# A change to a kernel

A Trainium2 kernel in Tile. Each change is traced through the code before it is run; then its result is given, and at the end why.

## The inputs

From the reference program:

~~~python
D_MODEL = 1024
BATCH = 1
SEQ = 2048
DEPTH = 1
DEC_BATCH = 1
DEC_SEQ = 64
PAST_LEN = 512
CHUNK = 64
D_PLE = 256
D_A = 1024
CONV_W = 3
H_B = 8
K_B = 128
V_B = 128
D_B = H_B * V_B
SPLIT_SIZES = (D_A, D_A, D_A, D_A, H_B * K_B, H_B * K_B, D_B, D_B, D_MODEL, D_MODEL)
N_IN = 4 * D_A + 2 * H_B * K_B + 2 * D_B + 2 * D_MODEL
EPS = 1e-6
QK_SCALE = K_B ** -0.5
kernel_name = 'hybrid_shortconv_hgrn2_stream_step'
_drawn_inputs = setup_inputs
def setup_inputs(seed: int = 0) -> dict:
    key = jax.random.key(seed)
    ks = jax.random.split(key, 20)
    nrm = jax.random.normal
    f32 = jnp.float32
    return {
        'x_prompt': nrm(ks[0], (BATCH, SEQ, D_MODEL), f32),
        'x_sample': nrm(ks[1], (DEC_BATCH, DEC_SEQ, D_MODEL), f32),
        'state_conv': nrm(ks[2], (DEPTH, DEC_BATCH, CONV_W - 1, D_A), f32),
        'state_hgrn': 0.5 * nrm(ks[3], (DEPTH, DEC_BATCH, H_B, K_B, V_B), f32),
        'p_prompt': nrm(ks[4], (DEPTH, BATCH, SEQ, D_PLE), f32),
        'p_sample': nrm(ks[5], (DEPTH, DEC_BATCH, DEC_SEQ, D_PLE), f32),
        'w_in': nrm(ks[6], (DEPTH, D_MODEL, N_IN), f32) * D_MODEL ** -0.5,
        'conv_w': nrm(ks[7], (DEPTH, CONV_W, D_A), f32) * CONV_W ** -0.5,
        'lb_raw': 0.1 * nrm(ks[8], (DEPTH + 1, H_B * K_B), f32),
        'g_pre': 1.0 + 0.05 * nrm(ks[9], (DEPTH, D_MODEL), f32),
        'g_onorm': 1.0 + 0.05 * nrm(ks[10], (DEPTH, D_B), f32),
        'w_a_out': nrm(ks[11], (DEPTH, D_A, D_MODEL), f32) * D_A ** -0.5,
        'w_b_out': nrm(ks[12], (DEPTH, D_B, D_MODEL), f32) * D_B ** -0.5,
        'w_o': nrm(ks[13], (DEPTH, D_MODEL, D_MODEL), f32) * D_MODEL ** -0.5,
        'g_post': 1.0 + 0.05 * nrm(ks[14], (DEPTH, D_MODEL), f32),
        'g_ple': 1.0 + 0.05 * nrm(ks[15], (DEPTH, D_MODEL), f32),
        'w_ple_gate': nrm(ks[16], (DEPTH, D_MODEL, D_MODEL), f32) * D_MODEL ** -0.5,
        'w_ple_proj': nrm(ks[17], (DEPTH, D_PLE, D_MODEL), f32) * D_PLE ** -0.5,
    }
def setup_inputs(seed=0):
    import zlib
    import numpy as np
    out = dict(_drawn_inputs(seed))
    spreads = {}
    factors = {'g_ple': 8.0}
    for name, (base, spread) in spreads.items():
        noise = np.random.default_rng([zlib.crc32(name.encode()), seed]).standard_normal(out[name].shape)
        drawn = base * np.exp(spread * noise) if base else spread * noise
        out[name] = __import__('jax').numpy.asarray(drawn.astype(out[name].dtype))
    for name, factor in factors.items():
        out[name] = (out[name] * factor).astype(out[name].dtype)
    return out
~~~

## The kernel

This version passes the check below. Parts that the changes do not touch are left out, as marked.

~~~python
from contextlib import ExitStack, nullcontext
from functools import partial
from itertools import zip_longest
import concourse.bass as bass
import concourse.tile as tile
from concourse import mybir
from concourse.masks import make_identity
from concourse._compat import with_exitstack
F32 = mybir.dt.float32
F32R = mybir.dt.float32r
I32 = mybir.dt.int32
AF = mybir.ActivationFunctionType
ALU = mybir.AluOpType
PSUM = bass.MemoryType.PSUM
DRAM = bass.MemoryType.DRAM
P = 128
D = 1024
KB = D // P
KH = KB // 2
NH = 8
CH = 64
SEQ = 2048
DEC = 64
TOK = SEQ + DEC
PLE = 256
EPS = 1e-6
# ... lines 27 to 37 stand in the diff
STEPS_AT += (36, 37, 40, 41, 42, 43, 49, 53)
STEPS_AT += (57, 58, 65, 67, 68, 69, 70, 76)
# ... lines 40 to 49 stand in the diff
                    groups.append(dict(off=o, len=min(2 * CH, b - o), sample=sample, first=t0 + o == 0, end=o + 2 * CH >= b))
# ... lines 51 to 58 stand in the diff
    ("c", "S3", "T3", True, False),
    ("d", "S1", "T1", True, False),
# ... lines 61 to 83 left out
):
    nc = tc.nc
    V, A, G, T, SP = nc.vector, nc.scalar, nc.gpsimd, nc.tensor, nc.sync
    blocks = plan()
    NPART = max(len(b["parts"]) for b in blocks)
    const = ctx.enter_context(tc.tile_pool(name="const", bufs=1))
    wp = ctx.enter_context(tc.tile_pool(name="wp", bufs=4))
    ring = ctx.enter_context(tc.tile_pool(name="ring", bufs=RING))
    small = ctx.enter_context(tc.tile_pool(name="small", bufs=4))
    dram = ctx.enter_context(tc.tile_pool(name="dram", bufs=1, space=DRAM))
    psg = ctx.enter_context(tc.tile_pool(name="psg", bufs=5, space=PSUM))
    psa = ctx.enter_context(tc.tile_pool(name="psa", bufs=3, space=PSUM))
    uid = [0]
# ... lines 97 to 113 stand in the diff
    V.memset(ones, 1.0)
    mhalf = const.tile([P, 1], F32, tag="mhalf", name="mhalf")
    V.memset(mhalf, -0.5)
    vec = const.tile([P, 9, KB], F32, tag="vec", name="vec")
# ... lines 118 to 126 stand in the diff
    lb0, lb1 = vec[:, 7, :], vec[:, 8, :]
    hist_p = const.tile([P, KB, 2], F32, tag="histp", name="hist_p")
# ... lines 129 to 132 left out
    def constants():
# ... lines 134 to 154 left out
        V.tensor_tensor(lb, lb, tmp, ALU.mult)
        V.tensor_scalar(omlb, lb, -1.0, 1.0, ALU.mult, ALU.add)
        V.tensor_scalar(nomlb, lb, 1.0, -1.0, ALU.mult, ALU.add)
# ... lines 158 to 164 stand in the diff
        raw = wp.tile([P, 4, P], F32, tag="raw", name=nm("raw"), bufs=5)
        SP.dma_start(raw, src)
        return raw
# ... lines 168 to 172 left out
        return wp.tile([P, 4, P], F32R, tag="lo", name=nm("lo"))
    def sum_tile(dt=F32):
        return wp.tile([P, 4, P], dt, tag="s", name=nm("s"), bufs=3)
    def split_w(raw, key=None, queue=SP):
        hi = wp.tile([P, 4, P], F32R, tag="hi", name=nm("hi"), bufs=5)
# ... lines 178 to 182 left out
        lo = wp.tile([P, 4, P], F32R, tag="lo", name=nm("lo"))
# ... lines 184 to 189 left out
        parts = []
# ... lines 191 to 196 left out
    last, hooks, copies, adds = [None], [], [None], [None]
# ... lines 198 to 219 left out
        for i, _ in enumerate(gen):
# ... lines 221 to 233 left out
        queue = SP if first else G
# ... lines 235 to 270 left out
        nxt = load(*groups[0])
# ... lines 272 to 291 left out
                yield
# ... lines 293 to 302 stand in the diff
                add = partial(T.matmul, ps[bank], skip_group_check=not start)
                add(hi[:, k, :], xhi, start=start and k == 0, stop=False)
                add(hi[:, k, :], xlo, start=False, stop=False)
# ... lines 306 to 310 left out
        for n, (bank, _, _, _, stop) in enumerate(PRODUCTS):
# ... lines 312 to 318 stand in the diff
                if n == 2 and mid is not None:
                    mid(copied.ins)
# ... lines 321 to 325 left out
            elif n == 5:
                sink(1, 0, u2, ps["c"])
                adds[0] = V.tensor_tensor(got[1], got[1], got[2], ALU.add).ins
                sink(1, 1, u2, got[1])
            elif n == 6:
# ... lines 331 to 341 stand in the diff
        if y is None:
            A.copy(dst, x)
        else:
            V.tensor_tensor(dst, x, y, ALU.add)
    def plain_group(i1, i2, hs, sink, raws=None, between=None):
        w, ps = {}, {}
        def split_of(c, h):
            key = ((i1, i2)[c], h)
            raw = raws[c, h] if raws else load_raw(w_blk[key])
# ... lines 351 to 355 left out
        def add(c, ks):
# ... lines 357 to 365 stand in the diff
        if between:
# ... lines 367 to 373 left out
        for c in range(2):
            if not between:
                with placed():
                    add(c, range(KB))
# ... lines 378 to 391 stand in the diff
            return narrow(t)
        return narrow(dict(B11=b11, B21=b21, T3=b12, T4=b21, T1=b11, B22=b22)[name])
    def in_turn(stages, operand):
        todo = [(st, n) for st in stages for n in range(7)]
# ... lines 396 to 400 left out
        for i, (st, n) in enumerate(todo):
            if n == 0:
                st["mid"], st["bank"] = [], {}
            xs = made.pop(i)
            for g in range(KH):
                i1, i2 = st["idx"] + g, st["idx"] + KH + g
                with tc.high_priority():
# ... lines 408 to 414 stand in the diff
                    xhi, xlo = xs[k]
                    add(hi[:, k, :], xhi, start=start and k == 0, stop=False)
                    add(hi[:, k, :], xlo, start=False, stop=False)
                    last[0] = add(lo[:, k, :], xhi, start=False, stop=k == KH - 1).ins
# ... lines 419 to 425 stand in the diff
                if n == 1:
                    st["sink"](g, 0, 0, ps, None)
                elif n == 2:
                    adds[0] = V.tensor_tensor(u2, u2, ps, ALU.add).ins
                elif n == 3:
                    with tc.high_priority():
                        copies[0] = A.copy(p7, ps).ins
# ... lines 433 to 439 stand in the diff
                    st["sink"](g, 1, 1, u2, p7)
                elif n == 6:
                    st["sink"](g, 0, 1, u2, ps)
# ... lines 443 to 446 left out
    def mm3(ps, w, act, k, c, ks=range(KB)):
        hi, lo = w[k // 4]
        xhi, xlo = act[k]
        T.matmul(ps, hi[:, k % 4, :], xhi[:, c], start=k == ks[0], stop=False)
        T.matmul(ps, hi[:, k % 4, :], xlo[:, c], start=False, stop=False)
        last[0] = T.matmul(ps, lo[:, k % 4, :], xhi[:, c], start=False, stop=k == ks[-1]).ins
    def cols_of(s):
        return slice(s["off"], s["off"] + s["n"])
    def gemm(idx, act, segs, anew=False):
# ... lines 456 to 462 stand in the diff
            hook()
# ... lines 464 to 470 stand in the diff
                for row, w in zip(pss, ws):
                    for ps, s in zip(row, segs):
# ... lines 473 to 479 left out
    def tiles_of(n):
        return [(i, min(i * P, n - P)) for i in range((n + P - 1) // P)]
    def rstd_of(ms_ap, out_ap, scale, start=0):
        scaled = V.tensor_scalar(out_ap, ms_ap, scale, EPS, ALU.mult, ALU.add).ins
        shape = [out_ap.shape[0], out_ap.shape[1]]
        G.tensor_tensor(out_ap, out_ap, mhalf[start : start + shape[0], :].to_broadcast(shape), ALU.pow)
        return scaled
    def cols_tile(n):
        return small.tile([P, (n + P - 1) // P], F32, tag=f"cols{n}", name=nm("cols"))
    def spread(cols, n):
        pb = ps_attn()
        with placed():
# ... lines 492 to 501 stand in the diff
        cols = cols_tile(n)
        with placed():
            for i, o in tiles_of(n):
                T.matmul(pc[:, i : i + 1], acc[:, o : o + P], ones, start=True, stop=True)
        rstd_of(pc[:, : cols.shape[1]], cols, 1.0 / D)
        return cols
    def col_rstds(accs, n):
        nt = len(tiles_of(n))
        cols = small.tile([P, nt * len(accs)], F32, tag=f"colsum{len(accs)}", name=nm("colsum"))
        parts = [cols[:, i * nt : (i + 1) * nt] for i in range(len(accs))]
        for acc, part in zip(accs, parts):
# ... lines 513 to 519 left out
    def rms(acc, out, segs, copy=A.copy):
        cols = col_rstds([acc[:, cols_of(sg)] for sg in segs], segs[0]["n"])
        yield
        for sg, col in zip(segs, cols):
            copy(out[:, cols_of(sg)], spread(col, sg["n"]))
        yield
    def sum_squares(j, src, acc, n):
# ... lines 527 to 542 stand in the diff
            for cols, o, i in todo[n : n + 2]:
                xts = [rt(512), rt(512)]
                for q, xt in enumerate(xts):
                    G.dma_start(xt, x_tok[o : o + P, q * 512 : q * 512 + 512])
                nxt.append((cols, i, xts))
            for cols, i, xts in now:
# ... lines 549 to 553 left out
                rstd_of(sc[:, 0:1], cols[:, i : i + 1], 1.0 / D)
            yield
    def sums_of(hc, pair):
# ... lines 557 to 563 stand in the diff
        V.tensor_tensor(half(t, 1), b21, half(t, 0), ALU.subtract)
        return s, t
    def split_sums(hc, s, t):
# ... lines 567 to 581 stand in the diff
            pair = asked
            for x, k in zip(pair, (i, i + KH)):
# ... lines 584 to 590 stand in the diff
            yield
            V.tensor_tensor(half(t, 0), b22, half(s, 0), ALU.subtract)
            V.tensor_tensor(half(t, 1), b21, half(t, 0), ALU.subtract)
            yield
            for sums_, lower, upper in ((s, "T1", "T3"), (t, "T2", "T4")):
                hi, lo = split_rt(sums_)
                hc[lower].append((half(hi, 0), half(lo, 0)))
                hc[upper].append((half(hi, 1), half(lo, 1)))
                yield
            hi, lo = split_rt(pair[1])
            hc["B21"].append((half(hi, 0), half(lo, 0)))
            hc["B22"].append((half(hi, 1), half(lo, 1)))
            yield
            if i + 1 < KH:
                asked = [load(i + 1), load(i + 1 + KH)]
            yield
    summed = []
    def first_operands(hc, rs, xs, hs):
        ends, added = [], []
        for k in range(KB):
# ... lines 611 to 621 stand in the diff
                hc["B21"].append(hs[k][0])
                hc["B22"].append(hs[k][1])
# ... lines 624 to 632 left out
    def gate_sink(outs):
        def sink(c, h, x, y):
# ... lines 635 to 638 left out
            else:
                into(half(outs[1], h), x, y)
                if h == 1:
                    A.activation(outs[1], outs[1], AF.Sigmoid)
# ... lines 643 to 654 stand in the diff
    def path_a(bl, hc, a, first, extra, ready=None):
        for j in range(KB):
            next(extra, None)
# ... lines 658 to 673 stand in the diff
                    into(half(ct, h), x, y)
# ... lines 675 to 681 left out
            for (o, ln, _), q, hist in zip(bl["runs"], pos, hists):
                d = conv[:, o : o + ln]
                A.mul(d, u[:, q : q + ln], cw[0][:, j : j + 1])
# ... lines 685 to 691 stand in the diff
                else:
                    A.activation(half(z, h), whole(x, y), AF.Silu)
            if j == KB - 1 and ready is not None:
# ... lines 695 to 698 left out
            a.append(split_rt(conv) if first else conv)
    def chunks(t):
        return t.rearrange("p (c t) -> p c t", t=CH)
# ... lines 702 to 708 stand in the diff
            else:
                into(half(qe, h), x, y)
        if hs and hd == 0:
# ... lines 712 to 726 stand in the diff
                A.activation(eq, lg, AF.Exp)
                exps = A.activation(lg, lg, AF.Exp, scale=-1.0).ins
# ... lines 729 to 732 left out
            for g in bl["groups"]:
                if g["sample"]:
# ... lines 735 to 751 stand in the diff
            V.scalar_tensor_tensor(qe, qe, QK_SCALE, eq, ALU.mult, ALU.mult)
            V.tensor_tensor(chunks(qx), chunks(qe), f.unsqueeze(2).to_broadcast([P, nch, CH]), ALU.mult)
# ... lines 754 to 761 left out
        return dict(eq=eq, f=f, ka=ka, kb=kb, qe=qe, qx=qx, vt=vt, z=z, last=bl["last"], carry=None)
    def cols3(t, nt):
        return t[:, : nt * P].rearrange("p (g c) -> p g c", c=P)
    def head_attn(ip, gs, d, hd):
        nt, ln = len(gs), gs[0]["len"]
        o0, n = gs[0]["off"], nt * ln
        qe, z, att = d["qe"], d["z"], atts[ip]
# ... lines 769 to 775 left out
                return small.tile([P, 1, P], F32, tag="one", name=nm("one"), bufs=5)
# ... lines 777 to 783 left out
        with placed():
            for i, g in enumerate(gs):
                T.transpose(p_k[:, i * P : i * P + P], cols(d["kb"], g), ident)
            for i, g in enumerate(gs):
                T.transpose(p_v[:, i * P : i * P + P], cols(d["vt"], g), ident)
# ... lines 789 to 798 stand in the diff
        with placed():
            for i, g in enumerate(gs):
                o = g["off"]
                if not single and i % 2 == 0:
                    m = min(2, nt - i)
                    T.matmul(firsts(p_a, i * P, m), d["ka"][:, o // 2 : o // 2 + P], firsts(qe, o, m), start=True, stop=True)
                T.matmul(p_a[:, i * P + CH : i * P + P], cols(d["kb"], g), qe[:, o + ln - CH : o + ln], start=True, stop=True)
        pa3 = cols3(p_a, nt)
# ... lines 807 to 813 stand in the diff
        yield
        p_u = ps_attn()
# ... lines 816 to 870 left out
    def path_b(bl, hc, first, kept, fills, hs, extra):
        def step_of(gen, extra):
            next(gen)
# ... lines 874 to 880 stand in the diff
        for hd in range(NH):
            d = head_prep(bl, hc, hd, first, hs)
# ... lines 883 to 886 left out
            wait = 3 if first and hd == 0 else 0
            for i, before in enumerate((wait, 0, wait, 1)):
                hooks.extend([None] * before)
# ... lines 890 to 898 stand in the diff
            if held is not None:
                hi, lo = held[j]
            else:
                raw = wp.tile([P, 4, P], F32, tag="raw", name=nm("raw"), bufs=5)[:, :2, :]
                SP.dma_start(raw, w_ple[j])
                with tc.high_priority():
                    hi = wp.tile([P, 4, P], F32R, tag="hi", name=nm("hi"), bufs=5)[:, :2, :]
# ... lines 906 to 914 stand in the diff
                    last[0] = T.matmul(pp, lo[:, k, :], xhi[:, c], start=False, stop=k == 1).ins
                with tc.high_priority():
                    if shared and j < 4 and s is bl["segs"][1]:
                        V.tensor_copy(t[:, c], pp)
                    else:
                        copied = copies[0] = A.copy(t[:, c], pp).ins
# ... lines 921 to 927 stand in the diff
                    SP.dma_start(lows["p", j], lo.bitcast(F32))
            with behind_all((copied,) if hooks else ()):
# ... lines 930 to 936 stand in the diff
        return t
    def merge(bl, a, kept, extra, ops, ready):
        segs = bl["segs"]
        ob, m, mg, loaded = [], [], [], {}
# ... lines 941 to 945 left out
        for j, pss in enumerate(gemms(W_A, a, segs)):
# ... lines 947 to 959 left out
        for j, pss in enumerate(gemms(W_B, ob, segs)):
# ... lines 961 to 996 left out
    def out_in_turn(mg, xo, acc):
        xo.extend([None] * KB)
        begun = set()
# ... lines 1000 to 1022 stand in the diff
        copy = V.tensor_copy if bl["last"] else A.copy
        yield from rms(acc, rs, segs, copy)
# ... lines 1025 to 1031 left out
            yield
        yield from rms(acc2, rs2, segs, copy)
# ... lines 1034 to 1049 stand in the diff
    def final_gate(bl, segs, h2, kept, queue=G):
        def fetch(j):
            return [reload(kept[kind, j]) for kind in "xp"] if j < KB else None
        nxt = fetch(0)
# ... lines 1054 to 1070 stand in the diff
            for hi, lo in h2[-KH:]:
                split(lo.bitcast(F32), hi, lo)
            yield
    def gate_in_turn(bl, h2, xo, kept):
# ... lines 1075 to 1086 stand in the diff
            with behind_all(m for m in copies + adds if m is not None):
                for gen, n in todo:
                    run(gen, n)
# ... lines 1090 to 1095 stand in the diff
    with tc.high_priority():
        ph0 = load_p(blocks[0], SP)
        raws = [rt(4 * P).rearrange("p (j k c) -> p j k c", j=2, c=P) for _ in range(KH)]
        raws = [raw[:, j] for raw in raws for j in range(2)]
        xs, w1 = [], {}
        def ask_ple(*js):
            for j in js:
# ... lines 1103 to 1110 stand in the diff
        ask_ple(0, 1)
        ask_x(2)
# ... lines 1113 to 1122 left out
        def held_split(j):
            both = rt(4 * P, F32R).rearrange("p (h k c) -> p h k c", h=2, c=P)
# ... lines 1125 to 1139 stand in the diff
        return ends
    for n, ks in enumerate(((0,), (1, 2), (3, 4), (5,), (6,), (7,))):
# ... lines 1142 to 1144 left out
        with placed():
            run(first_ple, 1)
# ... lines 1147 to 1158 stand in the diff
    ops = first_operands(hc, rs, xs, hs)
    second_ple = ple(blocks[1], ph, kepts[1], held)
    with behind_all(done):
        run(ops, 2)
    def next_k():
# ... lines 1164 to 1170 stand in the diff
    run(second_ple)
    run(ops)
    constants()
    fills = gates(blocks[0], hc, kepts[0], True)
    for bi, bl in enumerate(blocks):
        first, kept = bi == 0, kepts[bi]
        segs = bl["segs"]
# ... lines 1178 to 1182 left out
        nxt = None if bl["last"] else blocks[bi + 1]
        cols, a_first = [], []
# ... lines 1185 to 1200 left out
        if first:
            next(sums_ahead)
# ... lines 1203 to 1209 stand in the diff
                counts[at] += 1
            spread_out((ops, counts))
        if first:
            rows1 = []
            mg = merge(bl, a, kept, sums_ahead, ops, lambda ts: rows1.extend(narrow(half(t, 0)) for t in ts))
# ... lines 1215 to 1240 left out
        if nxt:
# ... lines 1242 to 1246 left out
            if first:
                run(final_gate(bl, segs, h2, kept))
        else:
# ... lines 1250 to 1256 stand in the diff
            assert not hooks
            first_rows = [narrow(half(t, 0)) for t in h2[:KH]]
# ... lines 1259 to 1261 left out
def kernel(**inputs):
# ... lines 1263 to 1277 left out
    arrays = dict(
        x_tok=x,
        x_fm=x.T,
        p_fm=p.T,
# ... lines 1282 to 1284 left out
        hist0=i["state_conv"][0, 0].reshape(2, KB, P).transpose(2, 1, 0),
        s0=i["state_hgrn"][0, 0],
# ... lines 1287 to 1293 stand in the diff
        hybrid_step(tc, **args)
    r = run_bass_kernel_spmd(nc, [arrays], core_ids=[0]).results[0]
    y = np.ascontiguousarray(r["y_fm"].T)
    conv = [np.ascontiguousarray(r[k].transpose(2, 1, 0)).reshape(1, 1, 2, D) for k in ("conv_p", "conv_s")]
    st = [r[k].reshape(1, 1, NH, P, P) for k in ("hgrn_p", "hgrn_s")]
    xp = np.concatenate([y[:CUT], y[CUT + DEC :]], 0).reshape(1, SEQ, D)
    return xp, y[CUT : CUT + DEC].reshape(1, DEC, D), conv[0], st[0], conv[1], st[1]
~~~

## The check

Each version is built for the chip and then run in the instruction-level simulator with its race detector on. The run must end, and the outputs must be finite and agree with the reference within bounds. A version can fail by a data race, a semaphore race, a deadlock, NaN or inf, wrong values, a read of memory that it has not written, or a refusal by the build. The simulator fills memory that was never written with NaN and refuses most reads of bytes that still belong to an earlier tile. Tile gives a tile its slot at its first write; tiles of one tag take their slots in the order in which the code first writes them, while other ready work may be reordered; a deadlock over slots is found when the kernel is built. The race detector takes semaphore waits and drains, with what follows from them, as order. Queue order serves between TensorE's matmuls and transposes, except in the row-tile case below; on another engine it does not order a compute instruction's write after an earlier compute instruction's read, whatever the distance. It also counts as data races, when nothing orders them, two engines on one PSUM bank and 32-partition quadrant, reads included; two matmuls from different row tiles of one tiling mode into one bank and quadrant; and two Pool instructions in which different Q7 cores both read or both write the same 16 partitions, the cores being counted from each operand's start partition. A wait on an engine's compute instruction covers its earlier compute instructions. Most reads of SBUF or PSUM bytes last written under another tensor's name are refused, padding included.

## Change 1, to the kernel above

~~~diff
--- before.py
+++ after.py
@@ -27,11 +27,10 @@
 QK_SCALE = 128 ** -0.5
 VA, BA, CA, ZA, QQ, FF, IV, ZB, GA, GB = range(10)
 W_A, W_B, W_O, W_G = 80, 88, 96, 104
-CUT = 1344
-BN = 704
-HN = BN // 2
-NB = TOK // BN
-RING = 51
+SIZES = (768, 704, 640)
+CUT = 1408
+MAXN = max(SIZES)
+RING = 50
 HALVES = 9
 LEAD = 7
 STEPS_AT = (0, 8, 9, 10, 12, 13, 14, 15, 20)
@@ -40,10 +39,11 @@
 STEPS_AT += (80, 81, 82, 83)
 def plan():
     out = []
-    for t0 in range(0, TOK, BN):
+    for i, n in enumerate(SIZES):
+        t0 = sum(SIZES[:i])
         runs, groups = [], []
         for lo, hi, sample in ((0, CUT, False), (CUT, CUT + DEC, True), (CUT + DEC, TOK, False)):
-            a, b = max(lo, t0) - t0, min(hi, t0 + BN) - t0
+            a, b = max(lo, t0) - t0, min(hi, t0 + n) - t0
             if a < b:
                 runs.append((a, b - a, sample))
                 for o in range(a, b, 2 * CH):
@@ -51,8 +51,8 @@
         npair = sum(g["len"] == 2 * CH for g in groups)
         assert all(g["len"] == 2 * CH for g in groups[:npair])
         parts = [groups[i : min(i + 4, npair)] for i in range(0, npair, 4)] + [[g] for g in groups[npair:]]
-        halves = [dict(t0=t0 + o, off=o, n=HN) for o in (0, HN)]
-        out.append(dict(t0=t0, n=BN, runs=runs, npair=npair, parts=parts, groups=groups, segs=halves, last=t0 + BN == TOK))
+        halves = [dict(t0=t0 + o, off=o, n=n // 2) for o in (0, n // 2)]
+        out.append(dict(t0=t0, n=n, runs=runs, npair=npair, parts=parts, groups=groups, segs=halves, last=t0 + n == TOK))
     return out
 PRODUCTS = (
     ("a", "A11", "B11", True, False),
@@ -97,17 +97,18 @@
     def nm(s):
         uid[0] += 1
         return f"{s}_{uid[0]}"
-    def rt(n=BN, dt=F32):
-        t = ring.tile([P, BN + 4], dt, tag="r", name=nm("r"))
-        return t if n is None else t[:, :n]
-    def hf(n=HN):
-        return ring.tile([P, HN + 32], F32, tag="hf", name=nm("hf"), bufs=HALVES)[:, :n]
+    def rt(n=MAXN + 2, dt=F32):
+        return ring.tile([P, MAXN + 2], dt, tag="r", name=nm("r"))[:, :n]
+    def hf(n):
+        return ring.tile([P, MAXN // 2], F32, tag="hf", name=nm("hf"), bufs=HALVES)[:, :n]
+    def wide(x):
+        return x.shape[1]
     def ps_attn():
         return psa.tile([P, 512], F32, tag="pa", name=nm("pa"))
-    def ps_gemm():
-        return psg.tile([P, 512], F32, tag="pg", name=nm("pg"))[:, :HN]
-    def spill(kind, j):
-        return dram.tile([P, BN], F32, tag=f"{kind}{j}", name=nm(kind), bufs=2)
+    def ps_gemm(n):
+        return psg.tile([P, 512], F32, tag="pg", name=nm("pg"))[:, :n]
+    def spill(kind, j, n):
+        return dram.tile([P, MAXN], F32, tag=f"{kind}{j}", name=nm(kind), bufs=2)[:, :n]
     ident = const.tile([P, P], F32, tag="ident", name="ident")
     make_identity(nc, ident)
     ones = const.tile([P, 1], F32, tag="ones", name="ones")
@@ -118,9 +119,9 @@
     g_pre, g_on, g_post, g_ple = (vec[:, i, :] for i in range(4))
     cw = [vec[:, 4 + i, :] for i in range(3)]
     caus = const.tile([P, 2, P], I32, tag="caus", name="caus")
-    keep = const.tile([P, BN], F32, tag="keep", name="keep")
+    keep = const.tile([P, MAXN], F32, tag="keep", name="keep")
     atts = [
-        const.tile([P, max(len(b["parts"][i]) for b in blocks), P], F32, tag=f"att{i}", name=f"att{i}") for i in range(NPART)
+        const.tile([P, max(len(b["parts"][i]) for b in blocks if i < len(b["parts"])), P], F32, tag=f"att{i}", name=f"att{i}") for i in range(NPART)
     ]
     lbt = const.tile([P, 4, KB], F32, tag="lbt", name="lbt")
     lb, omlb, nomlb, tmp = (lbt[:, i, :] for i in range(4))
@@ -158,7 +159,7 @@
     def split(src, hi, lo):
         return A.copy(hi, src).ins, V.tensor_tensor(lo, src, hi.bitcast(F32), ALU.subtract).ins
     def split_rt(src):
-        hi, lo = rt(dt=F32R), rt(dt=F32R)
+        hi, lo = rt(wide(src), F32R), rt(wide(src), F32R)
         split(src, hi, lo)
         return hi, lo
     def load_raw(src):
@@ -293,10 +294,11 @@
     def sgroup(i1, i2, hc, sink, first, mid=None, by_k=False):
         w = combined(i1, i2, first)
         ps, got = {}, {}
+        hn = wide(hc["B11"][0][0])
         def product(n, ks):
             bank, block, operand, start, _ = PRODUCTS[n]
             if bank not in ps:
-                ps[bank] = ps_gemm()
+                ps[bank] = ps_gemm(hn)
             hi, lo = w[block]
             for k in ks:
                 xhi, xlo = hc[operand][k]
@@ -312,7 +314,7 @@
             if n >= 4 or not by_k:
                 product(n, range(KH))
             if not stop:
-                got[n] = hf()
+                got[n] = hf(hn)
                 with tc.high_priority():
                     copied = A.copy(got[n], ps[bank])
                 copies[0] = copied.ins
@@ -331,11 +333,12 @@
                 sink(0, 1, u2, ps["d"])
             hook()
     def half(t, h):
-        return t[:, h * HN : (h + 1) * HN]
+        n = wide(t) // 2
+        return t[:, h * n : (h + 1) * n]
     def whole(x, y):
         if y is None:
             return x
-        t = hf()
+        t = hf(wide(x))
         V.tensor_tensor(t, x, y, ALU.add)
         return t
     def into(dst, x, y):
@@ -357,9 +360,9 @@
             for k in ks:
                 hi, lo = w[c, k // KH]
                 for h in range(2):
+                    xhi, xlo = hs[k][h]
                     if (c, h) not in ps:
-                        ps[c, h] = ps_gemm()
-                    xhi, xlo = hs[k][h]
+                        ps[c, h] = ps_gemm(wide(xhi))
                     T.matmul(ps[c, h], hi[:, k % KH, :], xhi, start=k == 0, stop=False)
                     T.matmul(ps[c, h], hi[:, k % KH, :], xlo, start=False, stop=False)
                     last[0] = T.matmul(ps[c, h], lo[:, k % KH, :], xhi, start=False, stop=k == KB - 1).ins
@@ -378,14 +381,14 @@
             for h in range(2):
                 sink(c, h, ps[c, h], None)
     def narrow(src):
-        one = rt(dt=F32R)
+        one = rt(2 * wide(src), F32R)
         split(src, half(one, 0), half(one, 1))
         return half(one, 0), half(one, 1)
     def operand_of(raw, name, k):
         (b11, b12), (b21, b22) = ([half(raw[i], h) for h in range(2)] for i in (k, k + KH))
         if name == "T2":
             V.tensor_tensor(b11, b12, b11, ALU.subtract)
-            t = hf()
+            t = hf(wide(b11))
             V.tensor_tensor(t, b22, b11, ALU.subtract)
             V.tensor_tensor(b12, b22, b12, ALU.subtract)
             V.tensor_tensor(b21, b21, t, ALU.subtract)
@@ -408,7 +411,7 @@
                     hi, lo = kept_w(i1, i2, IN_TURN[n][0], IN_TURN[n][0] in st["anew"])
                 start = n in (0, 2, 3, 5)
                 if start:
-                    st["bank"][g] = ps_gemm()
+                    st["bank"][g] = ps_gemm(wide(xs[0][0]))
                 ps = st["bank"][g]
                 add = partial(T.matmul, ps, skip_group_check=not start)
                 for k in range(KH):
@@ -419,7 +422,7 @@
                 if n == 6:
                     prepare(i + 1, g)
                 if n == 0:
-                    st["mid"].append(rt())
+                    st["mid"].append(rt(2 * wide(ps)))
                     with tc.high_priority():
                         copies[0] = A.copy(half(st["mid"][g], 0), ps).ins
                 u2, p7 = half(st["mid"][g], 0), half(st["mid"][g], 1)
@@ -433,7 +436,7 @@
                 elif n == 4:
                     st["sink"](g, 1, 0, u2, ps)
                 elif n == 5:
-                    p5 = hf()
+                    p5 = hf(wide(ps))
                     with tc.high_priority():
                         copies[0] = A.copy(p5, ps).ins
                     adds[0] = V.tensor_tensor(p7, p7, p5, ALU.add).ins
@@ -456,7 +459,7 @@
         w = load_w(idx, anew)
         outs = []
         for s in segs:
-            ps = ps_gemm()
+            ps = ps_gemm(s["n"])
             for k in range(KB):
                 mm3(ps, w, act, k, cols_of(s))
             outs.append(ps)
@@ -464,7 +467,7 @@
         return outs
     def gemm_late(idxs, act, segs, late):
         ws = [load_w(i) for i in idxs]
-        pss = [[ps_gemm() for _ in segs] for _ in idxs]
+        pss = [[ps_gemm(s["n"]) for s in segs] for _ in idxs]
         ks = [k for k in range(KB) if k != late] + [late]
         for part in (ks[:-1], ks[-1:]):
             with placed() if len(part) == 1 else nullcontext():
@@ -492,10 +495,10 @@
             for i, o in tiles_of(n):
                 T.transpose(pb[:, o : o + P], cols[:, i : i + 1].to_broadcast([P, P]), ident)
         return pb[:, :n]
-    def spread_all(cols):
-        rs = rt()
+    def spread_all(cols, n):
+        rs = rt(n)
         for h in range(2):
-            A.copy(half(rs, h), spread(cols[h], HN))
+            A.copy(half(rs, h), spread(cols[h], n // 2))
         return rs
     def col_rstd(acc, n):
         pc = ps_attn()
@@ -527,16 +530,16 @@
         if j == 0:
             A.activation(acc, src, AF.Square)
         else:
-            sq = hf() if n == HN else rt(n)
+            sq = hf(n) if n <= MAXN // 2 else rt(n)
             A.activation(sq, src, AF.Square)
             V.tensor_tensor(acc, acc, sq, ALU.add)
     def load_x(bl, k):
-        t = rt()
-        G.dma_start(t, x_fm[k * P : (k + 1) * P, bl["t0"] : bl["t0"] + BN])
+        t = rt(bl["n"])
+        G.dma_start(t, x_fm[k * P : (k + 1) * P, bl["t0"] : bl["t0"] + bl["n"]])
         return t
     def row_rstd(bl, out):
-        out.extend(cols_tile(HN) for _ in bl["segs"])
-        todo = [(cols, s["t0"] + o, i) for cols, s in zip(out, bl["segs"]) for i, o in tiles_of(HN)]
+        out.extend(cols_tile(s["n"]) for s in bl["segs"])
+        todo = [(cols, s["t0"] + o, i) for cols, s in zip(out, bl["segs"]) for i, o in tiles_of(s["n"])]
         nxt = []
         for n in range(0, len(todo) + 2, 2):
             now, nxt = nxt, []
@@ -557,7 +560,7 @@
         return split_sums(hc, *add_sums(pair))
     def add_sums(pair):
         (b11, b12), (b21, b22) = ([half(x, h) for h in range(2)] for x in pair)
-        s, t = rt(), rt()
+        s, t = rt(wide(pair[0])), rt(wide(pair[0]))
         V.tensor_tensor(half(s, 0), b12, b11, ALU.subtract)
         V.tensor_tensor(half(s, 1), b22, b12, ALU.subtract)
         V.tensor_tensor(half(t, 0), b22, half(s, 0), ALU.subtract)
@@ -567,15 +570,15 @@
         hi, lo = split_rt(s)
         hc["T3"].append((half(hi, 1), half(lo, 1)))
         hc["T1"].append((half(hi, 0), half(lo, 0)))
-        hi, lo = rt(dt=F32R), rt(dt=F32R)
+        hi, lo = rt(wide(t), F32R), rt(wide(t), F32R)
         done = split(t, hi, lo)
         hc["T2"].append((half(hi, 0), half(lo, 0)))
         hc["T4"].append((half(hi, 1), half(lo, 1)))
         return done
     def scaled_x(xk, k, rs):
         return V.scalar_tensor_tensor(xk, xk, g_pre[:, k : k + 1], rs, ALU.mult, ALU.mult)
-    def operands_in_steps(hc, cols, load):
-        rs = spread_all(cols)
+    def operands_in_steps(hc, cols, load, n):
+        rs = spread_all(cols, n)
         asked = [load(0), load(KH)]
         yield
         for i in range(KH):
@@ -584,7 +587,7 @@
                 scaled_x(x, k, rs)
                 yield
             (b11, b12), (b21, b22) = ([half(x, h) for h in range(2)] for x in pair)
-            s, t = rt(), rt()
+            s, t = rt(n), rt(n)
             hc["B11"].append(narrow(b11))
             V.tensor_tensor(half(s, 0), b12, b11, ALU.subtract)
             V.tensor_tensor(half(s, 1), b22, b12, ALU.subtract)
@@ -611,11 +614,11 @@
             with behind_all(ends[k - 2][1:] if k >= 2 else ()):
                 scaled_x(xs[k], k, rs)
             if k < KH:
-                tiles = [rt(dt=F32R) for _ in range(2)]
+                tiles = [rt(wide(xs[k]), F32R) for _ in range(2)]
                 ends.append([split(half(xs[k], h), half(tiles[h], 0), half(tiles[h], 1)) for h in range(2)][-1])
                 hs.append([(half(one, 0), half(one, 1)) for one in tiles])
             else:
-                hi, lo = rt(dt=F32R), rt(dt=F32R)
+                hi, lo = rt(wide(xs[k]), F32R), rt(wide(xs[k]), F32R)
                 ends.append(split(xs[k], hi, lo))
                 hs.append([(half(hi, h), half(lo, h)) for h in range(2)])
                 hc["B11"].append(hs[k - KH][0])
@@ -643,12 +646,12 @@
         return sink
     def keep_gates(kept, kind, j, outs):
         for q, t in enumerate(outs):
-            kept[kind, j + q] = spill(f"g{kind}_", j + q)
+            kept[kind, j + q] = spill(f"g{kind}_", j + q, wide(t))
             G.dma_start(kept[kind, j + q], t)
     def gates(bl, hc, kept, first):
         groups = [(kind, j) for kind in (GA, GB) for j in range(0, KB, 2)]
         for kind, j in groups[: -1 if first else None]:
-            outs = [rt(), rt()]
+            outs = [rt(bl["n"]), rt(bl["n"])]
             sgroup(kind * 8 + j, kind * 8 + j + 1, hc, gate_sink(outs), first, by_k=(kind, j) == groups[0] and not first)
             keep_gates(kept, kind, j, outs)
             yield
@@ -658,16 +661,17 @@
             n = bl["n"]
             pos = [r[0] + 2 * i for i, r in enumerate(bl["runs"])]
             hists = [hist_s if r[2] else hist_p for r in bl["runs"]]
-            ct, u, conv = rt(), rt(None), rt()
+            ct, u, conv = rt(n), rt(), rt(n)
+            hn = n // 2
             for q, hist in zip(pos, hists):
                 G.tensor_copy(u[:, q : q + 2], hist[:, j, :])
             left = {}
             def times_u(h, v):
                 for (o, ln, _), q in zip(bl["runs"], pos):
-                    lo, hi = max(o, h * HN), min(o + ln, (h + 1) * HN)
+                    lo, hi = max(o, h * hn), min(o + ln, (h + 1) * hn)
                     if lo < hi:
                         V.tensor_tensor(
-                            u[:, q + 2 + lo - o : q + 2 + hi - o], v[:, lo - h * HN : hi - h * HN], ct[:, lo:hi], ALU.mult
+                            u[:, q + 2 + lo - o : q + 2 + hi - o], v[:, lo - h * hn : hi - h * hn], ct[:, lo:hi], ALU.mult
                         )
             def sink_u(c, h, x, y):
                 if c == 1:
@@ -685,7 +689,7 @@
                 for w in (1, 2):
                     V.scalar_tensor_tensor(d, u[:, q + w : q + w + ln], cw[w][:, j : j + 1], d, ALU.mult, ALU.add)
                 G.tensor_copy(hist[:, j, :], u[:, q + ln : q + ln + 2])
-            z, b = rt(), rt()
+            z, b = rt(n), rt(n)
             def sink_z(c, h, x, y):
                 if c == 1:
                     into(half(b, h), x, y)
@@ -702,7 +706,9 @@
     def head_prep(bl, hc, hd, first, hs):
         n, npair = bl["n"], bl["npair"]
         nch, np1 = n // CH, npair * P
-        sf, qe = rt(), rt()
+        two_n = npair // 2
+        np2 = two_n * 2 * P
+        sf, qe = rt(n), rt(n)
         def sink_f(c, h, x, y):
             if c == 0:
                 A.activation(half(sf, h), whole(x, y), AF.Sigmoid)
@@ -712,15 +718,18 @@
             plain_group(FF * 8, QQ * 8, hs, sink_f)
         else:
             sgroup(FF * 8 + hd, QQ * 8 + hd, hc, sink_f, first)
-        lg, b, eq = rt(), rt(), rt()
+        lg, b, eq = rt(n), rt(n), rt(n)
         A.activation(lg, sf, AF.Ln, bias=lb[:, hd : hd + 1], scale=omlb[:, hd : hd + 1])
         A.activation(sf, sf, AF.Identity, bias=omlb[:, hd : hd + 1], scale=nomlb[:, hd : hd + 1])
         V.tensor_tensor_scan(b, keep[:, :n], lg, 0.0, ALU.mult, ALU.add)
         ref = chunks(b)[:, :, CH // 2 - 1 : CH // 2]
         V.tensor_tensor(chunks(lg), chunks(b), ref.to_broadcast([P, nch, CH]), ALU.subtract)
-        qc = small.tile([P, 2, BN // CH], F32, tag="qc", name=nm("qc"))
+        qc = small.tile([P, 2, MAXN // CH], F32, tag="qc", name=nm("qc"))
         f, r = qc[:, 0, :nch], qc[:, 1, :nch]
-        ka, kb, qx, vt, z = hf(HN + 32), rt(), rt(), rt(), rt()
+        ka, kb, qx, vt, z = hf(MAXN // 2), rt(n), rt(n), rt(n), rt(n)
+        na = (nch + 1) // 2 * CH
+        if npair % 2 and na < np1 // 2 + CH:
+            G.memset(ka[:, na : np1 // 2 + CH], 0.0)
         def scaled(after):
             with tc.issue_after(after):
                 A.activation(r, ref.rearrange("p c o -> p (c o)"), AF.Exp)
@@ -735,17 +744,20 @@
                     c = g["off"] // CH
                     V.tensor_copy(f[:, c : c + 1], r[:, c : c + 1])
             f2 = f[:, 1 : 2 * npair : 2]
-            ka3 = ka[:, : (nch + 1) // 2 * CH].rearrange("p (g t) -> p g t", t=CH)
-            two = kb[:, : 4 * P].rearrange("p (c q t) -> p c q t", q=4, t=CH)
-            rest = kb[:, 4 * P : np1].rearrange("p (g c t) -> p g c t", c=2, t=CH)[:, :, 0, :]
+            ka3 = ka[:, :na].rearrange("p (g t) -> p g t", t=CH)
+            two = kb[:, :np2].rearrange("p (c q t) -> p c q t", q=4, t=CH)
             def pairs(x, at):
-                return x[:, : 4 * P].rearrange("p (c e h t) -> p c e h t", e=2, h=2, t=CH)[:, :, :, at, :]
+                return x[:, :np2].rearrange("p (c e h t) -> p c e h t", e=2, h=2, t=CH)[:, :, :, at, :]
             V.tensor_tensor(ka3, chunks(sf)[:, 0:nch:2, :], chunks(lg)[:, 0:nch:2, :], ALU.mult)
             V.tensor_tensor(two[:, :, 1:3, :], pairs(sf, 1), pairs(lg, 1), ALU.mult)
-            V.tensor_tensor(kb[:, 4 * P :], sf[:, 4 * P :], lg[:, 4 * P :], ALU.mult)
-            by = f2[:, :4].rearrange("p (c e) -> p c e", e=2).unsqueeze(3).to_broadcast([P, 2, 2, CH])
-            V.tensor_tensor(two[:, :, 0:4:3, :], ka3[:, :4, :].rearrange("p (c e) t -> p c e t", e=2), by, ALU.mult)
-            V.tensor_tensor(rest, ka3[:, 4:npair, :], f2[:, 4:npair].unsqueeze(2).to_broadcast([P, npair - 4, CH]), ALU.mult)
+            if np2 < n:
+                V.tensor_tensor(kb[:, np2:], sf[:, np2:], lg[:, np2:], ALU.mult)
+            by = f2[:, : 2 * two_n].rearrange("p (c e) -> p c e", e=2).unsqueeze(3).to_broadcast([P, two_n, 2, CH])
+            V.tensor_tensor(two[:, :, 0:4:3, :], ka3[:, : 2 * two_n, :].rearrange("p (c e) t -> p c e t", e=2), by, ALU.mult)
+            if npair % 2:
+                V.tensor_tensor(
+                    kb[:, np2 : np2 + CH], ka3[:, npair - 1, :], f2[:, npair - 1 : npair].to_broadcast([P, CH]), ALU.mult
+                )
         def queries():
             f1, f2 = f[:, 0 : 2 * npair : 2], f[:, 1 : 2 * npair : 2]
             V.tensor_tensor(f2, f2, f1, ALU.mult)
@@ -789,10 +801,10 @@
         kt, v = tile3(0), tile3(1)
         A.copy(kt[rows], cols3(p_k, nt)[rows])
         pv3 = cols3(p_v, nt)
-        if nt == 4:
-            A.copy(v[:, 0:4:2, :], pv3[:, 0:4:2, :])
-            A.copy(v[:CH, 1:4:2, :], pv3[CH:, 1:4:2, :])
-            A.copy(v[CH:, 1:4:2, :], pv3[:CH, 1:4:2, :])
+        if nt % 2 == 0:
+            A.copy(v[:, 0:nt:2, :], pv3[:, 0:nt:2, :])
+            A.copy(v[:CH, 1:nt:2, :], pv3[CH:, 1:nt:2, :])
+            A.copy(v[CH:, 1:nt:2, :], pv3[:CH, 1:nt:2, :])
         else:
             A.copy(v[rows], pv3[rows])
         p_a = ps_attn()
@@ -807,7 +819,7 @@
         if single:
             V.copy_predicated(att[CH:, :1, CH:], caus[CH:, :1, CH:], pa3[CH:, :, CH:])
         elif nt == 1:
-            V.copy_predicated(att, caus[:, :1], pa3)
+            V.copy_predicated(att[:, :1], caus[:, :1], pa3)
         else:
             att4, pa4 = (x.rearrange("p (c e) t -> p c e t", e=2) for x in (att[:, :nt], pa3))
             V.copy_predicated(att4, caus.unsqueeze(1).to_broadcast([P, nt // 2, 2, P]), pa4)
@@ -874,7 +886,7 @@
             if extra is not None:
                 piece(extra)
         def keep_z(hd, z):
-            kept["o", hd] = spill("o", hd)
+            kept["o", hd] = spill("o", hd, wide(z))
             G.dma_start(kept["o", hd], z)
         if extra is not None:
             next(extra)
@@ -890,9 +902,10 @@
                 hooks.extend(partial(step_of, g, extra if i == 0 else None) for g in attn)
             hooks.append(partial(keep_z, hd, d["z"]))
     def load_p(bl, queue):
-        raws = [rt(), rt()]
+        n = bl["n"]
+        raws = [rt(n), rt(n)]
         for k, raw in enumerate(raws):
-            queue.dma_start(raw, p_fm[k * P : (k + 1) * P, bl["t0"] : bl["t0"] + BN])
+            queue.dma_start(raw, p_fm[k * P : (k + 1) * P, bl["t0"] : bl["t0"] + n])
         return raws
     def ple(bl, ph, kept, held=None, shared=False):
         for j in range(KB):
@@ -906,9 +919,9 @@
                     lo = low_tile()[:, :2, :]
                     A.copy(hi, raw)
                     SP.dma_start(lo.bitcast(F32), lows["p", j])
-            t = rt()
+            t = rt(bl["n"])
             for s in bl["segs"]:
-                pp, c = ps_attn()[:, :HN], cols_of(s)
+                pp, c = ps_attn()[:, : s["n"]], cols_of(s)
                 for k, (xhi, xlo) in enumerate(ph):
                     T.matmul(pp, hi[:, k, :], xhi[:, c], start=k == 0, stop=False)
                     T.matmul(pp, hi[:, k, :], xlo[:, c], start=False, stop=False)
@@ -921,7 +934,7 @@
             if bl["last"]:
                 kept["p", j] = t
             else:
-                kept["p", j] = spill("p", j)
+                kept["p", j] = spill("p", j, wide(t))
                 G.dma_start(kept["p", j], t)
                 if not shared:
                     lows["p", j] = dram.tile([P, 2, P], F32, tag=f"lop{j}", name=nm("low"), bufs=1)
@@ -930,7 +943,7 @@
                 hook()
             yield
     def reload(d, pace=False):
-        t = rt()
+        t = rt(wide(d))
         dma = G.dma_start(t, d)
         if pace:
             paced(dma)
@@ -1000,23 +1013,23 @@
         def sink(g, c, h, x, y):
             j = g + c * KH
             if not acc:
-                acc.append(rt())
+                acc.append(rt(wide(mg[0])))
             if xo[j] is None:
-                xo[j] = rt()
+                xo[j] = rt(wide(mg[0]))
             v = half(xo[j], h)
             into(v, x, y)
-            sum_squares(int(h in begun), v, half(acc[0], h), HN)
+            sum_squares(int(h in begun), v, half(acc[0], h), wide(v))
             begun.add(h)
         return dict(idx=W_O, raw=mg, sink=sink, anew=())
     def final_norm(bl, segs, xo, acc, h2, kept, raw=False):
-        c = slice(segs[0]["off"], segs[-1]["off"] + HN)
-        n = len(segs) * HN
-        acc2, rs, rs2 = rt(), rt(), rt()
+        c = slice(segs[0]["off"], segs[-1]["off"] + segs[-1]["n"])
+        n = sum(sg["n"] for sg in segs)
+        acc2, rs, rs2 = rt(bl["n"]), rt(bl["n"]), rt(bl["n"])
         xks = []
         def fetch():
             j = len(xks)
             if j < KB:
-                xks.append(rt())
+                xks.append(rt(bl["n"]))
                 G.dma_start(xks[j][:, c], x_fm[j * P : (j + 1) * P, segs[0]["t0"] : segs[0]["t0"] + n])
         for _ in range(3 if bl["last"] else 4):
             fetch()
@@ -1034,16 +1047,16 @@
         for j in range(KB):
             xj = xo[j][:, c]
             if kept is not None:
-                kept["x", j] = spill("x", j)
+                kept["x", j] = spill("x", j, bl["n"])
                 G.dma_start(kept["x", j], xo[j])
             if len(h2) <= j:
-                h2.append(rt() if raw else (rt(dt=F32R), rt(dt=F32R)))
-            t = h2[j] if raw else rt()
+                h2.append(rt(bl["n"]) if raw else (rt(bl["n"], F32R), rt(bl["n"], F32R)))
+            t = h2[j] if raw else rt(bl["n"])
             V.scalar_tensor_tensor(t[:, c], xj, g_ple[:, j : j + 1], rs2[:, c], ALU.mult, ALU.mult)
             if not raw:
                 split(t[:, c], h2[j][0][:, c], h2[j][1][:, c])
             elif kept is not None:
-                kept["h2", j] = spill("h2", j)
+                kept["h2", j] = spill("h2", j, bl["n"])
                 G.dma_start(kept["h2", j], t)
                 h2[j] = None
             yield
@@ -1054,17 +1067,17 @@
         for j in range(KB):
             pss = gemm(W_G + j, h2, segs)
             (xj, pj), nxt = nxt, fetch(j + 1)
-            t = rt()
+            t = rt(bl["n"])
             for s, ps in zip(segs, pss):
                 A.activation(t[:, cols_of(s)], ps, AF.Sigmoid)
             V.tensor_tensor(t, pj, t, ALU.mult)
             V.tensor_tensor(t, t, xj, ALU.add)
-            queue.dma_start(y_fm[j * P : (j + 1) * P, bl["t0"] : bl["t0"] + BN], t)
+            queue.dma_start(y_fm[j * P : (j + 1) * P, bl["t0"] : bl["t0"] + bl["n"]], t)
             yield
     def rows_again(kept, h2):
         for _ in range(2):
             for j in range(len(h2), len(h2) + KH):
-                hi, lo = rt(dt=F32R), rt(dt=F32R)
+                hi, lo = (rt(wide(kept["h2", j]), F32R) for _ in range(2))
                 paced(G.dma_start(lo.bitcast(F32), kept["h2", j]))
                 h2.append((hi, lo))
             yield
@@ -1075,12 +1088,12 @@
         def sink(g, c, h, x, y):
             j = g + c * KH
             v = whole(x, y)
-            gate = hf() if y is None else v
+            gate = hf(wide(v)) if y is None else v
             A.activation(gate, v, AF.Sigmoid)
             V.tensor_tensor(gate, gate, half(kept["p", j], h), ALU.mult)
             V.tensor_tensor(gate, gate, half(xo[j], h), ALU.add)
-            o = bl["t0"] + h * HN
-            (SP if (c, h) == (0, 1) else G).dma_start(y_fm[j * P : (j + 1) * P, o : o + HN], gate)
+            o = bl["t0"] + h * wide(v)
+            (SP if (c, h) == (0, 1) else G).dma_start(y_fm[j * P : (j + 1) * P, o : o + wide(v)], gate)
         return dict(idx=W_G, raw=h2, sink=sink, anew=())
     def spread_out(*plans):
         def steps(todo):
@@ -1090,6 +1103,7 @@
         for counts in zip_longest(*(plan for _, plan in plans), fillvalue=0):
             todo = [(gen, n) for (gen, _), n in zip(plans, counts) if n]
             hooks.append(partial(steps, todo) if todo else None)
+    n0 = blocks[0]["n"]
     kepts = [{} for _ in blocks]
     A.dma_start(vec, vecs)
     A.dma_start(hist_s, hist0)
@@ -1103,8 +1117,8 @@
                 SP.dma_start(raws[j], w_ple[j])
         def ask_x(n):
             for k in range(len(xs), len(xs) + n):
-                xs.append(rt())
-                SP.dma_start(xs[k], x_fm[k * P : (k + 1) * P, :BN])
+                xs.append(rt(n0))
+                SP.dma_start(xs[k], x_fm[k * P : (k + 1) * P, :n0])
         def ask_w(h):
             for c in range(2):
                 w1[c, h] = load_raw(w_blk[GB * 8 + KB - 2 + c, h])
@@ -1125,15 +1139,15 @@
             held.append((both[:, 0], both[:, 1]))
             return split(raws[j], *held[j])
         def split_p(raws):
-            out = [(rt(dt=F32R), rt(dt=F32R)) for _ in raws]
+            out = [(rt(wide(raw), F32R), rt(wide(raw), F32R)) for raw in raws]
             return out, [split(raw, *hl) for raw, hl in zip(raws, out)][-1]
         ph, done = split_p(ph0)
         with behind_all(done):
             done = [held_split(j) for j in range(2)][-1]
     first_ple = ple(blocks[0], ph, kepts[0], held, True)
-    acc, rs = rt(), rt()
+    acc, rs = rt(n0), rt(n0)
     def add_square(k):
-        sq = rt() if k else acc
+        sq = rt(n0) if k else acc
         ends = [A.activation(sq, xs[k], AF.Square).ins]
         if k:
             ends.append(V.tensor_tensor(acc, acc, sq, ALU.add).ins)
@@ -1147,12 +1161,12 @@
         with behind_all(done):
             done = held_split(n + 2)
     with behind_all((*done, *copies)):
-        cols = [col_rstd(half(acc, h), HN) for h in range(2)]
+        cols = [col_rstd(half(acc, h), n0 // 2) for h in range(2)]
         ph, done = split_p(ph1)
     with placed():
         run(first_ple, 1)
     with behind_all(done):
-        cols = [spread(col, HN) for col in cols]
+        cols = [spread(col, n0 // 2) for col in cols]
         done = A.copy(half(rs, 0), cols[0]).ins, V.tensor_copy(half(rs, 1), cols[1]).ins
     run(first_ple)
     hc, hs = new_operands(), []
@@ -1164,7 +1178,7 @@
         with placed():
             run(second_ple, 1)
         run(ops, 1)
-    outs = [rt(), rt()]
+    outs = [rt(n0), rt(n0)]
     with behind_all(done):
         plain_group(GB * 8 + KB - 2, GB * 8 + KB - 1, hs, gate_sink(outs), w1, next_k)
     keep_gates(kepts[0], GB, KB - 2, outs)
@@ -1203,7 +1217,7 @@
         mg, xo, h2, acc = [], [], [], []
         if nxt:
             hc = new_operands()
-            ops = operands_in_steps(hc, cols, partial(load_x, nxt))
+            ops = operands_in_steps(hc, cols, partial(load_x, nxt), nxt["n"])
         def steps_at(places, n):
             counts = [0] * n
             for at in places:
@@ -1250,7 +1264,7 @@
             plans = (0, 2, 1, 1, 0, 1, 2, 2, 2, 2), (1, 0, 1, 1, 2, 1, 2, 2, 1, 0, 1, 2, 2, 2, 2)
             spread_out((norms[1], plans[1]), (norms[0], plans[0]))
             raws = load_p(bl, G)
-            for j, _ in enumerate(final_gate(blocks[bi - 1], segs, rows2, kepts[bi - 1], SP)):
+            for j, _ in enumerate(final_gate(blocks[bi - 1], blocks[bi - 1]["segs"], rows2, kepts[bi - 1], SP)):
                 if j == 3:
                     ph = [split_rt(raw) for raw in raws]
             run(ple(bl, ph, kept))
@@ -1287,7 +1301,7 @@
     )
     arrays = {k: np.ascontiguousarray(v) for k, v in arrays.items()}
     outs = dict(y_fm=(D, TOK), conv_p=(P, KB, 2), conv_s=(P, KB, 2), hgrn_p=(NH, P, P), hgrn_s=(NH, P, P))
-    nc = bacc.Bacc("TRN2", target_bir_lowering=False, num_devices=1)
+    nc = bacc.Bacc("TRN2", target_bir_lowering=False, num_devices=1, dynamic_dma_scratch_size=4096)
     args = {k: nc.dram_tensor(k, a.shape, mybir.dt.from_np(a.dtype), kind="ExternalInput").ap() for k, a in arrays.items()}
     args |= {k: nc.dram_tensor(k, s, F32, kind="ExternalOutput").ap() for k, s in outs.items()}
     with tile.TileContext(nc) as tc:
~~~

### Trace

1. The diff, in order.
 - Constants: `SIZES = (768, 704, 640)`, `CUT` 1344 to 1408, `RING` 51 to 50.
 - `plan`: token ranges, runs, groups and halves for each block.
 - `rt`, `hf`, `ps_gemm`, `spill`: tags `r`, `hf`, `pg` and the DRAM tags; widths are now arguments.
 - `keep`, `atts`: 768 columns, and a guarded maximum.
 - `split_rt`, `sgroup`, `half`, `whole`, `narrow`, `operand_of`, `in_turn`: widths from `wide`; `gemm*`: from the segments.
 - `spread_all`, `sum_squares`, `load_x`, `row_rstd`, operand builders, `keep_gates`, `path_a`: widths from arguments, the block, its segments or `wide`.
 - `head_prep`: general pair count, a new `G.memset` on `ka`.
 - `head_attn`: `nt % 2 == 0`, and `att[:, :1]`.
 - `ple`, norms, gates, startup: widths; `final_gate` takes the earlier block's segments.
 - Build: `dynamic_dma_scratch_size=4096`.

2. The plan by hand. 768+704+640 = 2112 = `TOK`.
 - Block 0 covers 0..768: one run (0,768), six pairs, parts of 4 and 2, halves of 384.
 - Block 1 covers 768..1472: runs (0,640) and (640,64,sample), five pairs and a single, parts 4, 1, 1, halves of 352.
 - Block 2 covers 1472..2112: one run (0,640), five pairs, parts 4, 1, halves of 320, `last` true at 1472+640 = 2112.
 
 The assertion that the first `npair` groups are full holds in each. `kernel` cuts `y` at `CUT` and `CUT + DEC`, consistent with the plan.

3. `atts`. `NPART` is 3. Sizes are att0 = 4, att1 = max(2,1,1) = 2, att2 = 1 from block 1 alone. Does `b["parts"][i]` index past the end for blocks 0 and 2? The filter `if i < len(b["parts"])` closes it. The initial fill of `atts` is in left-out lines.

4. Does att1 keep a stale pattern when block 0 uses two entries and later blocks one? Block 0 writes entry 0 under mask `caus[:, 0]` and entry 1 under `caus[:, 1]`. Blocks 1 and 2 write `att[:, :1]` under `caus[:, :1]`, the same mask as entry 0, so every masked element is rewritten and the others are never touched. The slice is needed because `pa3` has one group and att1 now has two. The shapes agree: [128,1,128].

5. Space, in bytes per partition.
 - Ring: 708 fp32 is 2832, padded to 2848, times 51 = 145,248. Now 770 fp32 is 3080, padded to 3104, times 50 = 155,200. Growth 9,952.
 - `keep` +256, att1 +512. `hf` stays 384 fp32 × 9. `qc` is 88 then 96, both 96 padded. `cols{n}` becomes up to three tags of four 32-byte tiles, +256.
 
 Growth is 10,976. The Trainium skill's SBUF page puts the descriptor scratch at 16 KiB; at 4096 it returns 12,288. The total falls by 1,312, so the pools fit if they did before.

6. Does the smaller scratch starve a Pool DMA? The hang page lists too many descriptors on the Pool queue as a cause. The printed Pool transfers are row copies over 128 partitions: at 128 contiguous runs the DMA page gives nine descriptors per engine and side. Two descriptor groups of 16 partitions at 4096 bytes hold far more than one such transfer. How the builder recycles the ring is not printed, so a small doubt stays.

7. `u` in `path_a`. `rt()` now yields 770 columns. Block 0 uses 768+2 = 770, exactly full; block 1 needs 704+4 = 708; block 2 needs 642. The last history copy reads `u[:, q + ln : q + ln + 2]`, which is 768..770 in block 0. In block 1 the halves split at 352: run 0 gives 0..352 then 352..640, run 1 gives 640..704 with q = 642. `v` is indexed from `lo - h * hn`, inside 0..352. All of `u` that is read is written.

8. `kb` in `head_prep`.
 - Block 0: `two_n` = 3, `np2` = 768 = n. The guard `if np2 < n` skips an empty operand, and `npair % 2` is 0.
 - Blocks 1 and 2: `two_n` = 2, `np2` = 512. Columns 512..n are sf·lg, then 512..576 are replaced by `ka3[:, 4, :]` times `f2[:, 4:5]`, both [128,64].
 - `two` positions 1 and 2 take second halves and 0 and 3 take the scaled first halves, for three couples in block 0: `by` is [P,3,2,64] against `ka3[:, :6]` viewed [P,3,2,64].
 
 Every column is written before the transposes.

9. `ka` reads, `d["ka"][:, o // 2 : o // 2 + P]` for even i, so o = 0, 256, 512 and columns up to 384.
 - Block 0: nch = 12, `na` = 384. All written.
 - Block 1: nch = 11, `na` = 6·64 = 384. All written, the last by the sample chunk.
 - Block 2: nch = 10, `na` = 320. Would columns 320..384 be unwritten when part 1 reads 256..384? The new `G.memset(ka[:, na : np1 // 2 + CH], 0.0)` has bounds 320 and 320+64 = 384, under the same tile name. That closes it.

10. Is the memset legal and ordered? It is fp32 in SBUF on Pool, all 128 partitions. It is disjoint from the VectorE write of columns 0..320, and Tile makes the TensorE read depend on both. On Pool its neighbours map cores to the same partitions. It makes `ka` take its `hf` slot before the second product group's halves rather than at `mid`. `ka` would be live from `mid` to its attention anyway, so nine slots see about the same peak. No cycle shows.

11. Part of two in `head_attn`, block 0. Group 5 is mirrored in `kb` (positions 2, 3). The `v` branch with nt = 2 copies `0:2:2` straight and swaps halves for `1:2:2`; the attention mask uses `caus` with [P,1,2,P]; m = min(2,2) gives both first-half queries, with rows 64..128 of the product the odd pair's first keys. The three mirrorings agree. `tile3`'s storage for nt = 2, and the state lines 816 to 870, are left out.

12. PSUM. `ps_gemm` widths 384, 352, 320 and `ps_attn` stay inside 512 fp32, one bank. For 320, `tiles_of` gives offsets 0, 128, 192; overlapping transposes rewrite equal values in queue order on TensorE.

13. Widths through `wide`. `half(t, h)` relies on tiles being exactly n wide. Printed creators pass n: `gates`, `xo`, `acc`, `h2`, `narrow` with `2 * wide(src)`. `spill` returns the n-wide slice, and `reload` uses `wide(d)`, so no padding column is read. `sum_squares` sends 384 or less to `hf` and 640 or more to `rt`. `sgroup` reads `hc["B11"][0][0]`, which is present since its first product uses B11.

14. Mixed blocks. In the last iteration `segs` are 320 wide at offsets 0 and 320, while `rows2` is block 1 at 704. `final_gate(blocks[bi - 1], blocks[bi - 1]["segs"], ...)` uses 352-wide slices, and its tile is `rt(bl["n"])` of that block. Had the old `segs` stayed, 64 columns of `t` would have been unwritten. The call now covers 0..704.

15. Ring pressure and hooks. One slot fewer, two attention parts per head in blocks 0 and 2, and possibly ring tiles for nt = 2. `row_rstd` needs four steps for six tiles and finds four. Whether 50 slots make a cycle rests on left-out lines; nothing printed shows one.

16. Weighing. No fault follows from the printed lines. The residual risks are a slot deadlock at 50 and left-out attention lines. The riskiest new access is block 2's read of `ka` columns 320..384, closed by the `G.memset` whose bounds are exactly those. The forecast is a pass.

Verdict before the run: it passes the check (chance of passing: 76 in 100).

### Result

The version passed the check.

## Why change 1 passed

A near version read memory that it had not written, or went out of bounds:

~~~text
RuntimeError: Attempt to read data for sbuf tensor r_7271_30984 (id: 5530) accessed memory that's potentially conflicting with
  - r_5273_22176 (line 101, id: 3892)
  - r_6296_26695 (line 101, id: 4684)
~~~

From that version to this one:

~~~diff
--- before.py
+++ after.py
@@ -1265,5 +1265,5 @@
             spread_out((norms[1], plans[1]), (norms[0], plans[0]))
             raws = load_p(bl, G)
-            for j, _ in enumerate(final_gate(blocks[bi - 1], segs, rows2, kepts[bi - 1], SP)):
+            for j, _ in enumerate(final_gate(blocks[bi - 1], blocks[bi - 1]["segs"], rows2, kepts[bi - 1], SP)):
                 if j == 3:
                     ph = [split_rt(raw) for raw in raws]
~~~

It holds because nearly every width now comes from the block or tile in hand; `u`, `ka`, `keep` and `qc` are still sized by `MAXN`. The place where that could most easily have broken is the last iteration, which runs `final_gate` for `blocks[bi - 1]` while `segs` already describes `bl`.

Block 2 has 640 tokens in halves of 320; block 1 has 704 in halves of 352. `final_gate` allocates `t = rt(bl["n"])` for block 1, 704 columns, but fills it only through `t[:, cols_of(s)]`. With block 2's `segs` the sigmoids write 0..640. `V.tensor_tensor(t, pj, t, ALU.mult)` then reads all 704, so 640..704 were never written under that name and still hold bytes of earlier `r` tiles.

The near version's message refuses a read of an `r` tile conflicting with two earlier `r` tiles. That is likely this `t`, since the one differing line is the call; the message does not name the instruction. Passing `blocks[bi - 1]["segs"]` gives slices 0..352 and 352..704, all of `t`.

The rule, that most reads of bytes last written under another tensor's name are refused, comes from the check and the message. In the original passing kernel the same `segs` argument was safe: every block was `BN` wide with halves of `HN`.

On a chip. No chip run of this version is shown, and a pass in the simulator leaves that open.

The trace in hindsight. The forecast was right. Step 14 decided it: it compared the 320-wide segments with block 1's 704 and found the 64 columns of `t` that the old argument would leave unwritten. The run of the near version fits that. 

Step 16 named the read of `ka` columns 320..384 as the riskiest access; step 9's bounds for it, 320 and 384, recount correctly. The pass settles the doubts left in steps 5, 6, 10 and 15 for this check: the space total, the smaller descriptor scratch, the `hf` slots and the 50 ring slots. Those rested partly on left-out lines or on the builder's unprinted handling, as did `tile3` and the state lines in step 11.

To carry over. When equal blocks become unequal, check each call that handles an earlier block inside a later iteration: its segments must belong to the same block as the tile that they fill.
